# A change to a kernel

A Trainium2 kernel in raw Bass. Each change is traced through the code before it is run; then its result is given, and at the end why.

## The inputs

From the reference program:

~~~python
D_MODEL = 2048
BATCH = 1
SEQ = 256
DEPTH = 1
DEC_BATCH = 8
DEC_SEQ = 4
PAST_LEN = 256
PAGE_SIZE = 128
D_MIX = D_MODEL
CONV_CH = D_MIX // 2
CONV_W = 31
N_HEADS = 8
HEAD_DIM = (D_MIX - CONV_CH) // N_HEADS
ATT_W = N_HEADS * HEAD_DIM
ROT_DIM = HEAD_DIM // 4
ROPE_THETA = 500000.0
WINDOWS = (128, 512, 2048)
DILATIONS = (1, 4, 16)
Q_BLOCK = 128
WIN_MAX = max(WINDOWS)
ATT_SCALE = HEAD_DIM ** -0.5
IN_COLS = 2 * CONV_CH + 3 * ATT_W
N_ADA = 6
PEER_HEADS = 8
PEER_NKEYS = 128
PEER_DK = 128
PEER_TOPK = 16
N_EXPERTS = PEER_NKEYS * PEER_NKEYS
TOK_BLOCK = 128
EPS = 1e-6
kernel_name = 'hymba_conformer_dilated_peer_decode_step'
_drawn_inputs = setup_inputs
def setup_inputs(seed: int = 0) -> dict:
    key = jax.random.key(seed)
    ks = jax.random.split(key, 24)
    def nrm(k, shape, scale):
        return jax.random.normal(k, shape, jnp.float32) * scale
    lw = min(WIN_MAX, PAST_LEN)
    return {
        'x_prompt': nrm(ks[0], (BATCH, SEQ, D_MODEL), 1.0),
        'x_sample': nrm(ks[1], (DEC_BATCH, DEC_SEQ, D_MODEL), 1.0),
        'cache_k': nrm(ks[2], (DEPTH, DEC_BATCH, lw, N_HEADS, HEAD_DIM), 1.0),
        'cache_v': nrm(ks[3], (DEPTH, DEC_BATCH, lw, N_HEADS, HEAD_DIM), 1.0),
        'state_conv': nrm(ks[4], (DEPTH, DEC_BATCH, CONV_W - 1, CONV_CH), 0.5),
        'c_prompt': nrm(ks[5], (BATCH, D_MODEL), 1.0),
        'c_sample': nrm(ks[6], (DEC_BATCH, D_MODEL), 1.0),
        'w_ada': nrm(ks[7], (DEPTH, D_MODEL, N_ADA * D_MODEL), 0.1 * D_MODEL ** -0.5),
        'b_ada': nrm(ks[8], (DEPTH, N_ADA * D_MODEL), 0.01),
        'norm1_g': 1.0 + nrm(ks[9], (DEPTH, D_MODEL), 0.02),
        'w_in': nrm(ks[10], (DEPTH, D_MODEL, IN_COLS), D_MODEL ** -0.5),
        'conv_w': nrm(ks[11], (DEPTH, CONV_W, CONV_CH), CONV_W ** -0.5),
        'conv_b': nrm(ks[12], (DEPTH, CONV_CH), 0.01),
        'conv_ln_g': 1.0 + nrm(ks[13], (DEPTH, CONV_CH), 0.02),
        'conv_ln_b': nrm(ks[14], (DEPTH, CONV_CH), 0.01),
        'attn_out_g': 1.0 + nrm(ks[15], (DEPTH, N_HEADS, HEAD_DIM), 0.02),
        'w_out': nrm(ks[16], (DEPTH, D_MIX, D_MODEL), D_MIX ** -0.5),
        'norm2_g': 1.0 + nrm(ks[17], (DEPTH, D_MODEL), 0.02),
        'peer_wq': nrm(ks[18], (DEPTH, D_MODEL, PEER_HEADS * 2 * PEER_DK), D_MODEL ** -0.5),
        'peer_keys': nrm(ks[19], (DEPTH, PEER_HEADS, 2, PEER_NKEYS, PEER_DK), PEER_DK ** -0.5),
        'peer_u': nrm(ks[20], (DEPTH, N_EXPERTS, D_MODEL), D_MODEL ** -0.5),
        'peer_v': nrm(ks[21], (DEPTH, N_EXPERTS, D_MODEL), PEER_HEADS ** -0.5),
        'final_g': 1.0 + nrm(ks[22], (D_MODEL,), 0.02),
    }
def setup_inputs(seed=0):
    import zlib
    import numpy as np
    out = dict(_drawn_inputs(seed))
    spreads = {}
    factors = {'conv_b': 3.907,
     'conv_ln_g': 25.892,
     'conv_ln_b': 52.957,
     'final_g': 22.194,
     'attn_out_g': 18.397,
     'norm2_g': 14.639}
    for name, (base, spread) in spreads.items():
        noise = np.random.default_rng([zlib.crc32(name.encode()), seed]).standard_normal(out[name].shape)
        drawn = base * np.exp(spread * noise) if base else spread * noise
        out[name] = jnp.asarray(drawn.astype(out[name].dtype))
    for name, factor in factors.items():
        out[name] = (out[name] * factor).astype(out[name].dtype)
    return out
~~~

## The kernel

This version passes the check below. Parts that the changes do not touch are left out, as marked.

~~~python
from contextlib import ExitStack
import concourse.bass as bass
from concourse import mybir
F32 = mybir.dt.float32
F32R = mybir.dt.float32r
BF16 = mybir.dt.bfloat16
U32 = mybir.dt.uint32
ALU = mybir.AluOpType
ACT = mybir.ActivationFunctionType
AX_X = mybir.AxisListType.X
P = 128
D = 2048
KC = D // P
SEQ = 256
DB, DS = 8, 4
TS = DB * DS
T = SEQ + TS
# ... lines 18 to 24 left out
GW_P = HIST + SEQ
GW_S = HIST + DS
# ... lines 27 to 36 left out
ND = 208
NGT = T - ND
TBLKS = ND // TB
# ... lines 40 to 50 left out
ADA_TILES = N_ADA * D // 512
# ... lines 52 to 61 left out
Q_PEER = Q_WQ + KC // 2
CW = 32
# ... lines 64 to 84 stand in the diff
SILU_JOBS = 4
ADA_BESIDE = (0, 1, 0, 1, 0, 1, 0, 1, 0, 0)
# ... lines 87 to 98 left out
M_CP, M_NP, M_CS, M_NS, M_RC, M_RS, M_PERM = 0, 384, 768, 1056, 1344, 1632, 1920
M_N = M_PERM + P
# ... lines 101 to 106 stand in the diff
        return nc.alloc_sbuf_tensor_at(name, shape, dt, offset=offset)
    def sb(name, shape, dt=F32):
# ... lines 109 to 119 left out
    act_hl = sb("act_hl", [P, KC, 2, T], F32R)
    act_hi, act_lo = act_hl[:, :, 0, :], act_hl[:, :, 1, :]
    x_at = base[0]
# ... lines 123 to 127 left out
    rs_at = base[0]
# ... lines 129 to 133 left out
    tmp_s = sb("tmp_s", [P, 2, TS])
    small = sb("small", [P, 64])
    peer = base[0]
# ... lines 137 to 166 left out
    hF = at("hF", [P, KC, T], F32, zone + 27136)
# ... lines 168 to 192 left out
    gl_ahead = at("gl_ahead", [P, AHEAD, ND], F32, x_at)
    ahead_in = [at(f"ahead_in{k}", [P, UNIT], F32,
                   16512 + 4 * UNIT * k if k < 12 else peer + (24960, 29056, 59904, 89472)[k - 12]) for k in range(16)]
    ada_last = [at(f"ada_last{k}", [P, UNIT], F32, zone + (0 if k < 4 else 38400) + 4 * UNIT * k) for k in range(8)]
    w_first = [at(f"w_first{b}", [P, 2, 2, ND], F32R, peer + 3328 * b) for b in range(2)]
    w_rest = [at(f"w_rest{b}", [P, 2, 2, ND], F32R, peer + 6656 + 3328 * b) for b in range(PP - 1)]
    zs = [at(f"zs{b}", [P, 2, ND], F32, peer + 16640 + 1664 * b) for b in range(2)]
    gl = [at(f"gl{b}", [P, 2, ND], F32, peer + 19968 + 1664 * b) for b in range(2)]
    w_f = at("w_f", [P, 2, ND], F32, peer + 23296)
# ... lines 202 to 213 stand in the diff
    y_new = at("y_new", [P, KC, NGT], F32, peer + 76160)
    one1 = [at(f"one1_{b}", [P, 8, NK], F32, peer + 4096 * b) for b in range(2)]
    one2 = [at(f"one2_{b}", [P, 8, NK], F32, peer + 8192 + 4096 * b) for b in range(2)]
    stage = [at(f"stage{b}", [P, NK, TB], F32, peer + (51712, 16640)[b]) for b in range(2)]
    G_first = at("G_first", [P, 2, TBLKS, GI * TB], F32, peer + 76160)
    Gb = [at(f"Gb{b}", [P, TBLKS, GI * TB], F32, x_at + 6656 * b) for b in range(2)]
    i1T = at("i1T", [P, T], F32, mods_at)
    i2T = at("i2T", [P, T], F32, mods_at + 4 * T)
    gT = at("gT", [P, T], F32, mods_at + 8 * T)
    small_at = mods_at + 4 * N_ADA * KC * NC + 4 * V_CW
# ... lines 224 to 230 stand in the diff
    assert zone + 91264 <= nc.sbuf_usable_end
    ident, ones = consts[:, K_ID:K_ID + P], consts[:, K_ONE:K_ONE + P]
    iota = consts[:, K_IOTA:K_IOTA + NK]
    with ExitStack() as ctx:
        def sem(name):
            return ctx.enter_context(nc.semaphore(name))
        zb = ctx.enter_context(nc.psum_tensor("zb", [P, 4, 512], F32))
        vb = ctx.enter_context(nc.psum_tensor("vb", [P, 4, 512], F32))
# ... lines 239 to 330 left out
        w_hi_done = sem("w_hi_done")
        w_ready = sem("w_ready")
# ... lines 333 to 340 stand in the diff
        ug_in = [sem(f"ug_in{b}") for b in range(2)]
        vg_in = [sem(f"vg_in{b}") for b in range(2)]
        dots_done = sem("dots_done")
        hid_kept = sem("hid_kept")
# ... lines 345 to 360 left out
            return vb if isinstance(n, int) and (ADA_FIRST <= n < ADA_BEFORE or n >= ADA_BEFORE + ADA_MIXER) else zb
        def ahead_slot(u):
# ... lines 363 to 368 stand in the diff
            sp.wait_ge(lo_ready, 4 * q + s + 1)
            if isinstance(q, int) and q in tiles_before:
# ... lines 371 to 374 left out
        def split_hi(act, q, s):
# ... lines 376 to 381 left out
            act.activation(hi[s][:, :], raw[s][:, :], ACT.Copy).then_inc(hi_ready, 1)
        def split_lo(dve, q, s):
# ... lines 384 to 388 left out
            dve.tensor_tensor(lo[s][:, :], raw[s][:, :], hi[s][:, :].bitcast(F32), ALU.subtract) \
                .then_inc(lo_ready, 1)
        def open_unit(pe, q0, half, s, tile):
            if half == 0:
                pe.wait_ge(z_free, tile + s + 1)
            pe.wait_ge(lo_ready, 4 * (q0 + half) + s + 5)
            for j in range(8):
                k = 8 * half + j
# ... lines 397 to 415 left out
        def project(pe, q, parity, tile, after=None):
# ... lines 417 to 526 left out
        def _(pool):
            pool.memset(c_wide[:, :, :], 0.0).then_inc(zero_ready, 1)
            pool.wait_ge(x_in, 16)
            pool.tensor_tensor(sq[:, :, :], xT[:, :, :], xT[:, :, :], ALU.mult).then_inc(sq_ready, 1)
            pool.wait_ge(vecs_in, 16)
            pool.wait_ge(mods_ready, ADA_FIRST + 2)
            with pool.Fori(0, CT) as ct:
# ... lines 534 to 539 left out
                pool.tensor_tensor(out, window, taps, ALU.mult).then_inc(prod_step, 1)
                for k, n in enumerate((16, 8, 4, 2)):
                    pool.wait_ge(prod_step, 5 * ct + k + 1)
                    m = min(n, CONV_W - n)
                    pool.tensor_tensor(prod[:, :, 0:m], prod[:, :, 0:m], prod[:, :, n:n + m], ALU.add) \
                        .then_inc(prod_step, 1)
                pool.wait_ge(prod_step, 5 * ct + 5)
                pool.tensor_tensor(conv_y[:, bass.ds(ct, 1), SEQ:T].rearrange("p c t -> p t c"), prod[:, :, 0:1],
                                   prod[:, :, 1:2], ALU.add).then_inc(conv_s_done, 1)
                pool.wait_ge(conv_s_done, ct + 1)
            pool.wait_ge(z_half, CT)
            pool.dma_start(conv_out, glu[:, :, SEQ:GW]).then_inc(hist_out, 16)
# ... lines 552 to 572 left out
            for n in range(12, 32):
                if n in (12, 16):
# ... lines 575 to 577 left out
                    pool.tensor_copy(zq[:, :, :].rearrange("p h (b x) -> p h b x", x=ZB)[:, :, :, 0:DS],
                                     qkvT[:, 4 * g:4 * g + 4, SEQ:T].rearrange("p h (b s) -> p h b s", b=DB)) \
                        .then_inc(zq_ready, 1)
                load_cache(n)
            pool.wait_ge(prob_ready, len(JOBS))
# ... lines 583 to 595 stand in the diff
            def keep_block(blk):
                pool.wait_ge(g_copied, 2 * blk + 4)
# ... lines 598 to 600 left out
            for g in range(G_GROUPS):
                pool.wait_ge(g_ready, g + 1)
                for t in range(8 - ON_POOL, 8):
                    c = 8 * g + t
                    last = pool.tensor_scalar(one1[g % 2][:, t, :], iota, i1T[:, c:c + 1], gT[:, c:c + 1],
                                              ALU.is_equal, ALU.mult)
# ... lines 607 to 615 left out
            for t in range(2):
                gather(ug[t], u_rows, t, ug_in[t])
# ... lines 618 to 623 left out
            for g in range(1, NG - 1):
                if 2 <= g < NG - 2:
# ... lines 626 to 634 stand in the diff
                        if t + 2 < NGT:
                            pool.wait_ge(token_used, t + 1)
                            gather(vg[t % 2], v_rows, t + 2, vg_in[t % 2])
            pool.wait_ge(token_used, NGT)
# ... lines 639 to 643 left out
        def _(act):
# ... lines 645 to 670 left out
            def ada_out(n, b):
                act.wait_ge(row_turned, n + 1)
                act.wait_ge(ada_used, 8 * n + 8)
                rows = zb[:, b, :] if small_bank(n) is zb else vb[:, 1 + b, :]
                act.activation(ada_row[b][:, :], rows, ACT.Copy).then_inc(row_copied, 1)
            def first_tile(n, b):
                ada_out(n, b)
            def normed_hi(c, done, scale, shift):
# ... lines 679 to 684 left out
                act.activation(act_hi[:, 4 * c:4 * c + 4, :], hF[:, 4 * c:4 * c + 4, :], ACT.Copy).then_inc(h_hi, 1)
# ... lines 686 to 715 left out
            for j in range(12):
# ... lines 717 to 721 left out
                act.activation(qkvT[:, 2 * j:2 * j + 2, :], pair, ACT.Copy).then_inc(qkv_evac, 1)
# ... lines 723 to 738 left out
            def probs_out(n):
# ... lines 740 to 743 left out
                if sample:
# ... lines 745 to 747 left out
                    act.activation(pT[0:TS, 256:384], vb[0:TS, 2, 256:384], ACT.Copy).then_inc(pT_ready, 1)
                else:
                    act.activation(pT[:, :], vb[:, 2, 0:384], ACT.Copy).then_inc(pT_ready, 1)
            def attention_out(n):
                g, sample = JOBS[n]
                if sample:
                    act.wait_ge(o_rows, g + 1)
                    act.activation(o_row[:, :], vb[:, 3, 256:384], ACT.Copy).then_inc(o_rows_copied, 1)
# ... lines 756 to 760 left out
                else:
                    act.activation(oT[:, g, 0:SEQ], vb[:, 3, 0:256], ACT.Copy).then_inc(o_copied, 1)
# ... lines 763 to 768 left out
            for n in range(len(JOBS)):
# ... lines 770 to 788 left out
                if n == SILU_JOBS + 1:
                    act.wait_ge(ln_out, SILU_JOBS)
                    act.activation(act_hi[:, 0:CT, :], conv_y[:, :, :], ACT.Copy).then_inc(h_hi, 1)
# ... lines 792 to 806 left out
            for half in range(2):
                act.wait_ge(o_normed, half + 1)
                act.activation(act_hi[:, CT + 4 * half:CT + 4 * half + 4, :], oT[:, 4 * half:4 * half + 4, :], ACT.Copy) \
# ... lines 810 to 820 left out
            for j in range(KC // 2):
# ... lines 822 to 826 left out
                act.activation(hF[:, 2 * j:2 * j + 2, :], xT[:, 2 * j:2 * j + 2, :], ACT.Square).then_inc(sq_ready, 1)
# ... lines 828 to 832 left out
            root(vb[:, 0, 0:T], D, stat_ready, 2)
# ... lines 834 to 839 left out
            def score_copy(j):
# ... lines 841 to 843 left out
                act.activation(s_q[j % 2][:, :, :], vb[:, j % 2, :].rearrange("p (k d) -> p k d", k=4), ACT.Copy) \
                    .then_inc(s_copied, 1)
            for j in range(KC // 2):
                b = j % 2
                if j == 2:
# ... lines 849 to 861 stand in the diff
                    act.wait_ge(unit_used, 4 * Q_PEER + 4)
                if j == 1:
                    last_mods(ADA_LAST - 1)
                act.activation(qpT[:, 2 * j:2 * j + 2, :], zb[:, 2 * b:2 * b + 2, 0:T], ACT.Copy).then_inc(qp_copied, 1)
                if j >= 2:
                    score_copy(j - 2 if j == 2 else j - 1)
                if j == 2:
# ... lines 869 to 874 stand in the diff
                act.activation(g_exp[:, 0:hn, :], g_exp[:, 0:hn, :], ACT.Exp).then_inc(gate_out, 1)
            def picks_out(tt):
                t0, n = TOK_TILES[tt]
                act.wait_ge(picks_turned, tt + 1)
                for c, dst in enumerate((i1T, i2T, gT)):
                    act.activation(dst[:, t0:t0 + n], zb[:, 2, c * P:c * P + n], ACT.Copy) \
                        .then_inc(picks_copied, 1)
            def ahead_out(i):
# ... lines 883 to 888 stand in the diff
            for i in range(2, AHEAD_TOPK // 2):
                ahead_out(i)
# ... lines 891 to 900 left out
            def gate_block(blk, b, first):
                if not first:
                    act.wait_ge(g2_out[b], 8 * blk - 8 * b)
                for k in range(2):
                    g = 2 * blk + k
                    act.wait_ge(g_ready, g + 3)
                    rows = vb[:, 2 * k:2 * k + 2, :].rearrange("p a (t i) -> p (a t) i", t=4)
                    out = stage[b][:, :, 8 * k:8 * k + 8].rearrange("p i t -> p t i")
                    act.activation(out, rows, ACT.Copy)
                    kept = G_first[:, :, blk, :].rearrange("p b (i t) -> p b i t", t=TB)[:, :, :, 8 * k:8 * k + 8]
                    act.activation(kept, rows[:, :, 0:2 * GI].rearrange("p t (b i) -> p b i t", b=2), ACT.Copy) \
# ... lines 912 to 924 left out
            def round_w(e, pp, par):
                out = w_first[par] if pp == 0 else w_rest[pp - 1]
                act.wait_ge(w_mid, e + 1)
                act.activation(out[:, :, 0, :], w_f[:, :, :], ACT.Copy).then_inc(w_hi_done, 1)
            def weigh_hi(g, pp, par):
# ... lines 930 to 933 left out
                act.activation(out[:, :, 0, :], w_f[:, :, :], ACT.Copy).then_inc(w_hi_done, 1)
# ... lines 935 to 940 stand in the diff
                for i, t in enumerate(BATCH_ENDS):
# ... lines 942 to 944 left out
                    if i < 2 and n == token_unit(t) + 5:
                        act.wait_ge(ys_turned, i + 1)
                        act.activation(y_kept[i][:, :, :].rearrange("p k t -> p (k t)"), vb[:, 2, :], ACT.Copy) \
# ... lines 948 to 975 left out
            gelu(1)
            for c in range(7, 11):
                quad_hi(Q_PEER + c)
            round_w(2 * PP + 1, 1, 0)
            u_quad(Q_PEER + 10, 2, 2, 0)
            u_quad(Q_PEER + 11, 2, 3, 0)
            for g in range(2, NG - 1):
                body(g, g % 2)
            for c in range(2):
                quad_hi(Q_PEER + NK - 11 + c)
            def scaled(k):
                for c in range(4 * k, 4 * k + 4):
                    last = act.activation(fin[:, c, :], x2[:, c, :], ACT.Copy, scale=vecs[:, V_GF + c:V_GF + c + 1])
# ... lines 989 to 996 left out
            root(zb[:, 0, 0:T], D, stat_ready, 3)
# ... lines 998 to 1002 left out
        def _(pe):
# ... lines 1004 to 1013 left out
            def ada_quad(slots, n, b, part):
# ... lines 1015 to 1017 left out
                for s in range(4):
# ... lines 1019 to 1021 left out
                    for j in range(2):
                        k = 2 * u + j
                        rows = out[CW * (k % 4):CW * (k % 4) + CW, :]
                        done = pe.matmul(rows, c_wide[:, k, :], tile[:, 512 * j:512 * j + 512], start=(k < 4),
# ... lines 1026 to 1125 left out
            def mix_values(n, part):
# ... lines 1127 to 1149 left out
                if part:
# ... lines 1151 to 1155 left out
                    pe.transpose(vb[:, 3, 256:384], o_row[:, :], ident).then_inc(o_ready, 1)
# ... lines 1157 to 1223 left out
            for k in range(2):
                pe.matmul(vb[:, 0, 0:T], ones, hF[:, k, :], start=(k == 0), stop=False)
            pe.wait_ge(sq_ready, KC // 2 + 1)
            for k in range(KC - 2, KC):
                last = pe.matmul(vb[:, 0, 0:T], ones, hF[:, k, :], start=False, stop=(k == KC - 1))
# ... lines 1229 to 1234 left out
            def key_scores(j):
# ... lines 1236 to 1238 left out
                for hp in range(2 * j, 2 * j + 2):
# ... lines 1240 to 1243 left out
                    last = pe.matmul(vb[TS * (hp // 4):TS * (hp // 4) + TS, 3, NK * (hp % 4):NK * (hp % 4) + NK],
                                     qpT[:, hp, SEQ:T], keysT[:, hp, :], start=True, stop=True)
# ... lines 1246 to 1251 left out
            pe.wait_ge(h_split, 3)
            open_quad(pe, Q_WQ, 1, 2 * (CT + 12 + KC // 2))
# ... lines 1254 to 1274 stand in the diff
                q_pair(j)
                key_scores(j - 1)
            key_scores(KC // 2 - 1)
            def turn_picks(tt):
# ... lines 1279 to 1283 left out
                for c in range(3):
                    for g in range(groups):
                        rows = slice(n * g, n * g + n)
                        last = pe.matmul(zb[m * g:m * g + m, 2, c * P:c * P + n], picks[rows, c, 0:m],
                                         ident[rows, rows], start=True, stop=True)
                last.then_inc(picks_turned, 1)
            def ahead(c):
# ... lines 1291 to 1298 left out
                done = pe.matmul(zb[:, i % 2, 0:ND], ahead_in[ahead_slot(u)][:, P * (c % 8):P * (c % 8) + P],
                                 hF[:, k, 0:ND], start=(k == 0), stop=(k == KC - 1))
# ... lines 1301 to 1325 left out
            def u_quad(q, p, pp, n=None):
                for s in range(4):
# ... lines 1328 to 1331 left out
                    for j in range(8):
                        k = 8 * (s % 2) + j
                        w_h, w_l = hi[s][:, j * P:(j + 1) * P], lo[s][:, j * P:(j + 1) * P]
                        if k == KC - 1:
                            pe.matmul(zb[:, bank, 0:ND], w_l, act_hl[:, k, 0, 0:ND], start=False, stop=False)
                        last = pe.matmul(zb[:, bank, 0:2 * ND], w_h, act_hl[:, k, :, 0:ND], start=(k == 0), stop=(k == KC - 1))
                        if k < KC - 1:
                            last = pe.matmul(zb[:, bank, 0:ND], w_l, act_hl[:, k, 0, 0:ND], start=False, stop=False)
# ... lines 1340 to 1342 left out
            def v_blocks(q, c, par, bank, e0, e1):
                s = c % 4
                for e in range(e0, e1):
                    v_h, v_l = hi[s][:, P * e:P * e + P], lo[s][:, P * e:P * e + P]
                    w = w_first[par] if e < 2 else w_rest[e // 2 - 1]
                    if e == GI - 1:
                        pe.matmul(vb[:, bank, 0:ND], v_l, w[:, e % 2, 0, :], start=False, stop=False)
                    last = pe.matmul(vb[:, bank, 0:2 * ND], v_h, w[:, e % 2, :, :], start=(e == 0), stop=(e == GI - 1))
                    if e < GI - 1:
                        last = pe.matmul(vb[:, bank, 0:ND], v_l, w[:, e % 2, 0, :], start=False, stop=False)
                return last
            def v_unit(q, g, c, par):
# ... lines 1355 to 1373 stand in the diff
                    pe.wait_ge(ys_kept, t // TS)
                pe.wait_ge(w_col_ready, t + 1)
                pe.wait_ge(vg_in[b], 8 * (t - b) + 16)
                for j in range(4):
                    last = pe.matmul(vb[TS * j:TS * j + TS, 2, :], w_col[b][:, :], vg[b][:, 512 * j:512 * j + 512],
                                     start=(t % TS == 0), stop=(t in BATCH_ENDS))
                last.then_inc(token_used, 1)
            def turn_sums(i):
                pe.wait_ge(ys_copied, i + 1)
                for kk in range(4):
# ... lines 1384 to 1391 stand in the diff
                    if n == token_unit(t) + 4:
                        turn_sums(i)
# ... lines 1394 to 1438 left out
        def _(dve):
            steps = [0]
            def mark(ins):
                steps[0] += 1
                return ins.then_inc(dve_step, 1)
            def settle():
                dve.wait_ge(dve_step, steps[0])
# ... lines 1446 to 1488 left out
            def take_mods(n, b):
                dve.wait_ge(row_turned, n + 3)
                dve.tensor_tensor(mods[:, bass.ds(4 * n, 4), :],
                                  small_bank(n)[:, 3, 64 * b:64 * b + 4 * NC].rearrange("p (c r) -> p c r", c=4),
                                  vecs[:, bass.ds(V_ADA + 4 * n, 4)].unsqueeze(2).to_broadcast([P, 4, NC]),
                                  ALU.add).then_inc(mods_ready, 1)
# ... lines 1495 to 1539 left out
            def convolve(n0, n1):
                for n in range(n0, n1):
# ... lines 1542 to 1548 left out
                    else:
                        dve.wait_ge(conv_step, n - turn + 1)
                        dve.scalar_tensor_tensor(out, window, tap, out, ALU.mult, ALU.add).then_inc(conv_step, 1)
            for j in range(CT):
# ... lines 1553 to 1557 left out
                dve.tensor_tensor(row[:, :, HIST:GW_P], zb[:, 2 * b:2 * b + 1, 0:SEQ],
                                  sig[:, 0:SEQ].unsqueeze(1), ALU.mult).then_inc(z_half, 1)
# ... lines 1560 to 1569 left out
            def rope(head):
# ... lines 1571 to 1575 left out
                dve.tensor_tensor(r, vb[0:ROT, 0, 0:T], sin, ALU.mult).then_inc(rope_step, 1)
                dve.tensor_tensor(row, row, cos, ALU.mult).then_inc(rope_step, 1)
                dve.wait_ge(rope_step, 2 * head + 2)
                dve.tensor_tensor(row, row, r, ALU.add).then_inc(rope_done, 1)
# ... lines 1580 to 1595 left out
            def front(n):
# ... lines 1597 to 1601 left out
                dve.scalar_tensor_tensor(sc[n % 2][:, 0:width], vb[:, n % 2, 0:width], SCALE,
                                         masks[:, neg:neg + width], ALU.mult, ALU.add).then_inc(masked, 1)
# ... lines 1604 to 1633 left out
            for n in range(len(JOBS)):
# ... lines 1635 to 1644 left out
                if n == 1:
                    inverse_rms(2)
                    dve.tensor_tensor(conv_y[:, :, :], conv_y[:, :, :], over(rs[:, :], CT), ALU.mult).then_inc(ln_z, 1)
# ... lines 1648 to 1659 left out
            for half in range(2):
                split_lo(dve, Q_OUT + 1, half)
                dve.wait_ge(inv_spread, half + 1)
# ... lines 1663 to 1666 left out
            for half in range(2):
                dve.wait_ge(h_hi, 6 + half)
                dve.wait_ge(o_normed, 1 + half)
# ... lines 1670 to 1672 left out
            def residual(j, b, used):
# ... lines 1674 to 1688 left out
                dve.tensor_tensor(x, x, tmp_s[:, :, :], ALU.add).then_inc(x1_tile, 1)
# ... lines 1690 to 1692 left out
            with dve.Fori(1, KC // 4) as m:
                for b in range(2):
# ... lines 1695 to 1699 left out
                    dve.tensor_tensor(hF[:, 0:2, :], hF[:, 0:2, :], hF[:, bass.ds(2 * j - 2, 2), :], ALU.add) \
# ... lines 1701 to 1703 left out
            for c in range(4):
                ks = slice(4 * c, 4 * c + 4)
                mark(dve.tensor_tensor(hF[:, ks, :], xT[:, ks, :], over(rs[:, :], 4), ALU.mult))
                settle()
# ... lines 1708 to 1711 left out
            def best_rows(rows, src, k):
                for r, row in rows:
                    mark(dve.max(sv[:, row, 0:8], src[:, r, :]))
                settle()
                for r, row in rows:
# ... lines 1717 to 1720 left out
                for r, row in rows:
                    mark(dve.max(sv[:, row, 8:16], s_work[:, r, :]))
                settle()
                for r, row in rows:
                    mark(dve.max_index(si_u[:, row, 8:16], sv[:, row, 8:16], s_work[:, r, :]))
                settle()
# ... lines 1727 to 1729 left out
            for j in range(KC // 2):
                if j >= 3:
# ... lines 1732 to 1753 stand in the diff
                dve.sem_inc(z_free, 2)
            for j in range(KC // 2 - 2, KC // 2):
# ... lines 1756 to 1759 left out
            for tt, hn in enumerate(TOPK_HEADS):
# ... lines 1761 to 1763 left out
                mark(dve.tensor_tensor(cand[:, 0:hn, 0:16], first[:, :, 0:1].to_broadcast([P, hn, TOPK]), second, ALU.add))
                mark(dve.tensor_tensor(cand[:, 0:hn, 16:72].rearrange("n h (a b) -> n h a b", a=7),
                                       first[:, :, 1:8].unsqueeze(3).to_broadcast([P, hn, 7, 8]),
                                       second[:, :, 0:8].unsqueeze(2).to_broadcast([P, hn, 7, 8]), ALU.add))
                mark(dve.tensor_tensor(cand[:, 0:hn, 72:80], first[:, :, 8:16], second[:, :, 0:1].to_broadcast([P, hn, 8]),
                                       ALU.add))
                settle()
# ... lines 1771 to 1774 left out
                settle()
# ... lines 1776 to 1778 left out
                settle()
                for h in range(hn):
                    mark(dve.max(fv[:, h, 8:16], c_work[:, h, :]))
                settle()
                for h in range(hn):
                    mark(dve.max_index(fi3[:, h, 8:16], fv[:, h, 8:16], c_work[:, h, :]))
                dve.tensor_tensor(g_exp[:, 0:hn, :], fv[:, 0:hn, :], fv[:, 0:hn, 0:1].to_broadcast([P, hn, TOPK]),
                                  ALU.subtract).then_inc(gate_in, 1)
                settle()
# ... lines 1788 to 1790 left out
                settle()
                mark(dve.tensor_copy(f_t[:, 0:n], f_au[:, 0:n]))
                mark(dve.tensor_copy(f_r[:, 0:n], f_bu[:, 0:n]))
                settle()
                mark(dve.scalar_tensor_tensor(f_9[:, 0:n], f_t[:, 0:n], 9.0, f_r[:, 0:n], ALU.is_equal, ALU.mult))
                mark(dve.tensor_scalar(f_0[:, 0:n], f_t[:, 0:n], 1.0, 0.0, ALU.subtract, ALU.max))
# ... lines 1797 to 1821 left out
                dve.tensor_tensor(picks[:, 2, 0:hn * TOPK].rearrange("n (h k) -> n h k", h=hn), g_exp[:, 0:hn, :],
                                  small[:, H:H + hn].unsqueeze(2).to_broadcast([P, hn, TOPK]), ALU.mult) \
                    .then_inc(picks_ready, 1)
            dve.wait_ge(mods_ready, ADA_TILES + 2)
            mark(dve.tensor_scalar(m_g5[:, :, :], m_g5[:, :, :], 1.0, None, ALU.add))
            dve.wait_ge(picks_copied, 3 * 3)
            mark(dve.scalar_tensor_tensor(e_f[:, :], i1T[:, ND:T], float(NK), i2T[:, ND:T], ALU.mult, ALU.add))
            settle()
            dve.tensor_copy(idx[:, :], e_f[:, :]).then_inc(idx_ready, 1)
            for g in range(G_GROUPS):
                b = g % 2
                dve.wait_ge(g_ready, g + 1)
                for t in range(8 - ON_POOL):
                    c = 8 * g + t
                    dve.tensor_scalar(one1[b][:, t, :], iota, i1T[:, c:c + 1], gT[:, c:c + 1], ALU.is_equal, ALU.mult)
                dve.tensor_tensor(one2[b][:, :, :], over(iota, 8),
                                  i2T[:, 8 * g:8 * g + 8].unsqueeze(2).to_broadcast([P, 8, NK]),
                                  ALU.is_equal).then_inc(one_ready, 1)
            def add_halves(q, p, pp):
                b = pp % 2
                dve.wait_ge(unit_used, 4 * q + 8)
                halves = zb[:, 2 * b:2 * b + 2, 0:2 * ND].rearrange("p e (h t) -> p e t h", h=2)
                dve.tensor_reduce(zs[b][:, :, :], halves, AX_X, ALU.add).then_inc(z_sum, 1)
            def weigh(e, pp, par, gates_wait):
# ... lines 1846 to 1858 left out
                dve.tensor_tensor(w_f[:, :, :].rearrange("p e (b t) -> p e b t", t=TB),
                                  values.rearrange("p e (b t) -> p e b t", t=TB), gates, ALU.mult).then_inc(w_mid, 1)
            def weigh_lo(e, pp, par):
                out = w_first[par] if pp == 0 else w_rest[pp - 1]
                dve.wait_ge(w_hi_done, e + 1)
# ... lines 1864 to 1879 stand in the diff
                    dve.wait_ge(token_used, t - 1)
                dve.tensor_scalar(w_col[t % 2][:, :], iota[:, 0:TS], consts[:, K_IOTA + t % TS:K_IOTA + t % TS + 1],
                                  w_s[:, t:t + 1], ALU.is_equal, ALU.mult).then_inc(w_col_ready, 1)
            def residual_gathered():
                dve.wait_ge(ys_turned, 3)
                dve.wait_ge(x1_in, 16)
                for j in range(4):
                    out = y_new[:, 4 * j:4 * j + 4, :]
                    for i, n in enumerate((TS, SEQ - ND - TS)):
# ... lines 1889 to 1898 stand in the diff
                mark(dve.tensor_tensor(x2[:, :, ND:T], x2[:, :, ND:T], y_new[:, :, :], ALU.add))
            def beside(n):
# ... lines 1901 to 1909 stand in the diff
                    dve.wait_ge(hid_gelu, i + 1)
                    dve.tensor_tensor(w_s[:, 8 * i:8 * i + 8], hid_s[:, 8 * i:8 * i + 8],
                                      gT[:, ND + 8 * i:ND + 8 * i + 8], ALU.mult).then_inc(w_s_ready, 1)
                for t in tokens_at(n + 2):
                    column(t)
                if n == token_unit(NGT - 1) + 14:
                    residual_gathered()
                if LAST_QUADS <= n < LAST_QUADS + 8:
                    k = 2 * (n - LAST_QUADS)
                    mark(dve.tensor_tensor(acc[:, k:k + 2, 0, :], acc[:, k:k + 2, 0, :], acc[:, k:k + 2, 1, :], ALU.add))
                if n >= LAST_QUADS + 8:
                    settle()
                    for k in range(4 * (n - LAST_QUADS - 8), 4 * (n - LAST_QUADS - 7)):
                        mark(dve.scalar_tensor_tensor(x2[:, k, 0:ND], acc[:, k, 0, :], m_g5[:, k, 0:1], x2[:, k, 0:ND],
                                                      ALU.mult, ALU.add))
# ... lines 1925 to 1933 left out
            def add_sums(q, g, c):
                dve.wait_ge(unit_used, 4 * q + c % 4 + 5)
                dve.tensor_tensor(acc[:, c, :, :], acc[:, c, :, :],
                                  vb[:, c % 2, 0:2 * ND].rearrange("p (h t) -> p h t", h=2), ALU.add).then_inc(vb_free, 1)
# ... lines 1938 to 1976 left out
            for c in range(KC):
# ... lines 1978 to 1991 left out
                if c in (9, 13):
# ... lines 1993 to 1996 left out
                    dve.tensor_tensor(sq[:, k, :], sq[:, k, :], sq[:, k + 1, :], ALU.add).then_inc(sq_added, 1)
            inverse_rms(5)
            for k in range(4):
                dve.wait_ge(fin_scaled, k + 1)
                rows = fin[:, 4 * k:4 * k + 4, :]
                dve.tensor_tensor(rows, rows, over(rs[:, :], 4), ALU.mult).then_inc(y_ready, 1)
_OUTS = [("y", (P, KC, T)), ("k", (P, H, T)), ("v", (P, H, T)), ("conv", (P, CT, GW - SEQ))]
def kernel(**a):
# ... lines 2005 to 2008 left out
    def channels(x, *rest):
# ... lines 2010 to 2026 left out
    for at, v in ((V_G1, a["norm1_g"]), (V_G2, a["norm2_g"]), (V_GF, a["final_g"]), (V_LNG, a["conv_ln_g"]),
                  (V_LNB, a["conv_ln_b"]), (V_CB, a["conv_b"]), (V_AG, a["attn_out_g"]), (V_ADA, b_ada)):
# ... lines 2029 to 2082 left out
~~~

## The check

Each version is built for the chip and then run in the instruction-level simulator with its race detector on. The run must end, and the outputs must be finite and agree with the reference within bounds. A version can fail by a data race, a semaphore race, a deadlock, NaN or inf, wrong values, a read of memory that it has not written, or a refusal by the build. The simulator fills memory that was never written with NaN and refuses most reads of bytes that still belong to an earlier tile.

## Change 1, to the kernel above

~~~diff
--- before.py
+++ after.py
@@ -64,21 +64,21 @@
 KV_PAIRS = 3 * H // 2
 G_GROUPS = ND // 8
 AHEAD_BESIDE_G = KC * (AHEAD - AHEAD_TOPK)
-NR = 64
-NT = NGT - NR
-ROWS = 2 * NR
+ROW_LEAD = 8
 BATCH_ENDS = (TS - 1, 2 * TS - 1, NGT - 1)
 def chunk_unit(c):
-    return 53 * c // 48 - 8
+    return 53 * (2 * c + 1) // 48 - 8
 def token_unit(t):
     return 42 + 21 * t // 5 + 6 * (t // TS)
 LAST_QUADS = 32 * (NG - 3) - 12
 def chunks_at(n):
-    return [c for c in range(4 * NGT) if chunk_unit(c) == n]
+    return [c for c in range(2 * NGT) if chunk_unit(c) == n]
+def rows_at(n):
+    return [t for t in range(4, NGT) if chunk_unit(2 * t) - ROW_LEAD == n]
 def tokens_at(n):
     return [t for t in range(NGT) if token_unit(t) == n]
 def batches_at(n, delay):
-    return [i for i in range(NGT // 8) if chunk_unit(32 * i + 31) + delay == n]
+    return [i for i in range(NGT // 8) if chunk_unit(16 * i + 15) + delay == n]
 ON_POOL = 2
 ZB = TS + DS
 JOBS = [(0, 0), (0, 1), (1, 0), (2, 0), (3, 0), (1, 1), (4, 0), (5, 0), (6, 0), (7, 0)]
@@ -101,6 +101,7 @@
 def layer_kernel(nc, xT_d, cT_d, glu0_d, w_ada_d, w_in_d, w_out_d, w_q_d, keys_d, u_d, v_d, u_rows, v_rows, ck_d, cv_d,
                  vecs_d, consts_d, masks_d, y_d, k_out, v_out, conv_out):
     spill_d = nc.dram_tensor("x1_spill", [P, KC * T], F32).ap()
+    h_rows_d = nc.dram_tensor("h_rows", [NGT, D], F32).ap()
     gates_d = nc.dram_tensor("gates", [TBLKS, P, NK * TB], F32).ap()
     base = [16512]
     def at(name, shape, dt, offset):
@@ -202,12 +203,8 @@
     acc = at("acc", [P, KC, 2, ND], F32, peer + 24960)
     ug = [at(f"ug{b}", [P, D], F32, peer + 51584 + 8192 * b) for b in range(2)]
     vg = [at(f"vg{b}", [P, D], F32, peer + 76160 + 8192 * b) for b in range(2)]
-    h_rows = [at(f"h_rows{b}", [ROWS, 2, 512], F32R, (x_at + 14336, peer + 67968)[b]) for b in range(2)]
-    h_tail = at("h_tail", [P, 512], F32R, peer + 72064)
-    twice = at("twice", [P, KC, 2, NT], F32, peer + 74112)
-    pick = at("pick", [ROWS, NR], F32R, peer + 96768)
-    pick_tail = at("pick_tail", [P, 4, NT], F32R, peer + 97024)
-    lo_rows = at("lo_rows", [P, 1], F32, peer + 97280)
+    h_rows = [at(f"h_rows{b}", [NGT, 2, 512], F32, (x_at + 14336, peer + 67968)[b]) for b in range(2)]
+    h_wide = [at(f"h_wide{b}", [P, 1024], F32, (x_at + 14336, peer + 67968)[b]) for b in range(2)]
     ys = at("ys", [P, 512], F32, peer + 74112)
     y_kept = [at(f"y_kept{b}", [P, 4, P], F32, peer + 92544 + 2048 * b) for b in range(2)]
     x2 = at("x2", [P, KC, T], F32, peer + 51584)
@@ -224,7 +221,7 @@
     idx = at("idx", [P, NGT], U32, small_at)
     hid_s = at("hid_s", [P, NGT], F32, small_at + 384)
     w_s = at("w_s", [P, NGT], F32, small_at + 768)
-    hid_4 = at("hid_4", [P, 64], F32, rs_at)
+    hid_2 = at("hid_2", [P, 32], F32, rs_at)
     w_col = [at(f"w_col{b}", [P, TS], F32, rs_at + 256 + 128 * b) for b in range(2)]
     e_f = at("e_f", [P, NGT], F32, rs_at + 512)
     fin = at("fin", [P, KC, T], F32, x_at)
@@ -333,8 +330,8 @@
         vb_free = sem("vb_free")
         hs_turned = sem("hs_turned")
         hs_copied = sem("hs_copied")
-        hs_split = sem("hs_split")
-        twice_ready = sem("twice_ready")
+        rows_out = sem("rows_out")
+        row_in = [sem(f"row_in{r}") for r in range(4)]
         spread = sem("spread")
         ys_kept = sem("ys_kept")
         idx_ready = sem("idx_ready")
@@ -363,6 +360,8 @@
             if u >= 2 * AHEAD - 4:
                 return 12 + u % 4
             return u if u < 4 else (8 if (u - 4) % 8 < 4 else 4) + u % 4
+        def h_row(t):
+            return act_hl[32 * (t % 4):32 * (t % 4) + 1, :, :, ND:ND + 64].bitcast(F32)
         def over(ap, n):
             return ap.unsqueeze(1).to_broadcast([ap.shape[0], n, ap.shape[1]])
         def load(sp, q, s, dst_src):
@@ -583,13 +582,21 @@
             pool.dma_start(keysT[:, :, :], keys_d).then_inc(keys_in, 16)
             pool.wait_ge(h_split, 3)
             pool.dma_start(spill_d, xT[:, :, :].rearrange("p k t -> p (k t)")).then_inc(spilled, 16)
-            pool.wait_ge(hs_turned, 1)
-            pool.tensor_copy(twice[:, :, :, :], hF[:, :, ND + NR:T].unsqueeze(2).to_broadcast([P, KC, 2, NT])) \
-                .then_inc(twice_ready, 1)
+            for b in range(2):
+                pool.wait_ge(hs_copied, b + 1)
+                pool.dma_start(h_rows_d[:, 1024 * b:1024 * b + 1024],
+                               h_rows[b][:, :, :].rearrange("t j d -> t (j d)")).then_inc(rows_out, 16)
             def gather(dst, rows_d, t, done):
                 pool.indirect_dma_start(out=dst[:, :], out_offset=None, in_=rows_d,
                                         in_offset=bass.IndirectOffsetOnAxis(ap=idx[:, t:t + 1], axis=0)) \
                     .then_inc(done, 16)
+            def spread_half(c):
+                t, j = c // 2, c % 2
+                pool.wait_ge(row_in[t % 4], 16 * (t // 4) + 16)
+                if c >= 2:
+                    pool.wait_ge(dots_done, c - 1)
+                pool.partition_broadcast(h_wide[j][:, :], h_row(t)[:, 8 * j:8 * j + 8].rearrange("p k h d -> p (k h) d"),
+                                         channels=P).then_inc(spread, 1)
             def load_gates(g):
                 src = gates_d[:, :, GI * TB * g:GI * TB * (g + 1)].rearrange("b p x -> p b x")
                 pool.dma_start(Gb[g % 2][:, :, :], src).then_inc(gates_in[g % 2], 16)
@@ -626,9 +633,11 @@
                     pool.wait_ge(w_ready, PP * g + PP)
                     load_gates(g + 2)
                 for n in range(32 * (g - 2), 32 * (g - 1)):
+                    for c in chunks_at(n + 2):
+                        spread_half(c)
                     for c in chunks_at(n):
-                        t = c // 4
-                        if c % 4 == 3 and t + 2 < NGT:
+                        t = c // 2
+                        if c % 2 and t + 2 < NGT:
                             pool.wait_ge(dots_done, c + 1)
                             gather(ug[t % 2], u_rows, t + 2, ug_in[t % 2])
                     for t in tokens_at(n):
@@ -849,13 +858,8 @@
                     act.wait_ge(spilled, 16)
                     act.wait_ge(hs_turned, 1)
                     for b2 in range(2):
-                        act.activation(h_rows[b2][:, :, :], vb[:, 2 * b2:2 * b2 + 2, :], ACT.Copy).then_inc(hs_copied, 1)
-                    for r in (0, NR):
-                        last = act.activation(pick[r:r + NR, :], ident[r:r + NR, r:r + NR], ACT.Copy)
-                    last.then_inc(hs_copied, 1)
-                if j == 3:
-                    act.wait_ge(hs_turned, 2)
-                    act.activation(h_tail[:, :], vb[:, 2, :], ACT.Copy).then_inc(hs_copied, 1)
+                        act.activation(h_rows[b2][:, :, :], vb[0:NGT, 2 * b2:2 * b2 + 2, :], ACT.Copy) \
+                            .then_inc(hs_copied, 1)
                 if j < KC // 2 - 1:
                     next_hi(Q_WQ, j)
                 else:
@@ -869,6 +873,11 @@
                     score_copy(1)
             score_copy(KC // 2 - 1)
             act.activation(s_s[:, :, :], vb[:, 3, :].rearrange("p (k d) -> p k d", k=4), ACT.Copy).then_inc(s_copied, 1)
+            def row_load(t):
+                if t >= 4:
+                    act.wait_ge(spread, 2 * (t - 4) + 2)
+                act.dma_start(h_row(t).rearrange("p k h d -> p (k h) d"),
+                              h_rows_d[t:t + 1, :].rearrange("t (c d) -> t c d", d=64)).then_inc(row_in[t % 4], 16)
             def gate_exp(tt):
                 hn = TOPK_HEADS[tt]
                 act.wait_ge(gate_in, tt + 1)
@@ -883,6 +892,9 @@
                 act.wait_ge(ahead_used, 2 * i + 2)
                 act.activation(gl_ahead[:, i, :], zb[:, i % 2, 0:ND], ACT.Gelu).then_inc(ahead_gelu, 1)
             act.wait_ge(spilled, 16)
+            act.wait_ge(rows_out, 32)
+            for t in range(4):
+                row_load(t)
             for i in range(2):
                 ahead_out(i)
             gate_exp(0)
@@ -935,6 +947,8 @@
             def keep_sums():
                 act.activation(ys[:, :], vb[:, 2, :], ACT.Copy).then_inc(ys_copied, 1)
             def beside(n):
+                for t in rows_at(n):
+                    row_load(t)
                 for i in batches_at(n, 3):
                     act.wait_ge(hid_kept, i + 1)
                     act.activation(hid_s[:, 8 * i:8 * i + 8], hid_s[:, 8 * i:8 * i + 8], ACT.Gelu).then_inc(hid_gelu, 1)
@@ -1254,21 +1268,12 @@
             pe.wait_ge(h_ready, 8)
             pe.wait_ge(mods_ready, ADA_TILES + 2)
             for k in range(KC):
-                for r in (0, NR):
-                    last = pe.matmul(vb[r:r + NR, k // 4, P * (k % 4):P * (k % 4) + P], hF[:, k, ND:ND + NR], ident,
-                                     start=True, stop=True)
+                last = pe.matmul(vb[0:NGT, k // 4, P * (k % 4):P * (k % 4) + P], hF[:, k, ND:T], ident,
+                                 start=True, stop=True)
             last.then_inc(hs_turned, 1)
-            def turn_tail():
-                pe.wait_ge(twice_ready, 1)
-                for k in range(KC):
-                    j, kk = k // 4, k % 4
-                    last = pe.matmul(vb[2 * NT * j:2 * NT * j + 2 * NT, 2, P * kk:P * kk + P],
-                                     twice[:, k, :, :].rearrange("p s t -> p (s t)"), ident, start=True, stop=True)
-                last.then_inc(hs_turned, 1)
             pe.wait_ge(keys_in, 16)
             q_pair(2)
-            pe.wait_ge(hs_split, 2)
-            turn_tail()
+            pe.wait_ge(hs_copied, 2)
             key_scores(0)
             key_scores(1)
             for j in range(3, KC // 2):
@@ -1355,19 +1360,6 @@
                 pe.wait_ge(vb_free, KC * g + c + 1)
                 pe.wait_ge(lo_ready, 4 * q + c % 4 + 5)
                 v_blocks(q, c, par, c % 2, 0, GI).then_inc(unit_used, 1)
-            def spread_row(c):
-                if c == 0:
-                    pe.wait_ge(hs_copied, 3)
-                else:
-                    pe.wait_ge(dots_done, c)
-                t, j = c // 4, c % 4
-                if t < NR:
-                    one, rows = pick[:, t:t + 1], h_rows[j // 2][:, j % 2, :]
-                else:
-                    if c == 4 * NR:
-                        pe.wait_ge(hs_split, 3)
-                    one, rows = pick_tail[:, j, t - NR:t - NR + 1], h_tail[:, :]
-                pe.matmul(vb[:, 3, :], one.to_broadcast([P, P]), rows, start=True, stop=True).then_inc(spread, 1)
             def value_token(t):
                 b = t % 2
                 if t and t % TS == 0:
@@ -1384,8 +1376,6 @@
                     last = pe.transpose(vb[:, 2, P * kk:P * kk + P], ys[:, P * kk:P * kk + P], ident)
                 last.then_inc(ys_turned, 1)
             def beside(n):
-                for c in chunks_at(n):
-                    spread_row(c)
                 for t in tokens_at(n):
                     value_token(t)
                 for i, t in enumerate(BATCH_ENDS):
@@ -1732,22 +1722,6 @@
                     best_keys(j - 3 if j == 3 else j - 2)
                 if j == 3:
                     best_keys(1)
-                if j == 2:
-                    for b2 in range(2):
-                        dve.wait_ge(hs_copied, b2 + 1)
-                        rest = h_rows[b2][NR:ROWS, :, :]
-                        dve.tensor_tensor(rest, vb[NR:ROWS, 2 * b2:2 * b2 + 2, :], rest.bitcast(F32), ALU.subtract) \
-                            .then_inc(hs_split, 1)
-                    sides = ident.rearrange("p (j s t) -> p s j t", j=4, s=2)
-                    mark(dve.tensor_tensor(pick_tail[:, :, :], sides[:, 1], sides[:, 0], ALU.subtract))
-                    settle()
-                    mark(dve.tensor_reduce(lo_rows[:, :], pick_tail[:, :, :].bitcast(F32).rearrange("p j t -> p (j t)"),
-                                           AX_X, ALU.max))
-                if j == 3:
-                    settle()
-                    dve.wait_ge(hs_copied, 4)
-                    dve.scalar_tensor_tensor(h_tail[:, :], vb[:, 2, :], lo_rows[:, 0:1], h_tail[:, :].bitcast(F32),
-                                             ALU.mult, ALU.subtract).then_inc(hs_split, 1)
                 if j < KC // 2 - 1:
                     next_lo(Q_WQ, j)
                 dve.wait_ge(qp_copied, j + 1)
@@ -1864,16 +1838,16 @@
                 dve.tensor_tensor(out[:, :, 1, :], w_f[:, :, :], out[:, :, 0, :].bitcast(F32), ALU.subtract) \
                     .then_inc(w_ready, 1)
             def dot(c):
-                t, j = c // 4, c % 4
+                t, j = c // 2, c % 2
                 b = t % 2
                 if j == 0:
                     dve.wait_ge(ug_in[b], 8 * (t - b) + 16)
-                if c >= 64 and c % 32 == 0:
-                    dve.wait_ge(hid_kept, c // 32 - 1)
+                if c >= 32 and c % 16 == 0:
+                    dve.wait_ge(hid_kept, c // 16 - 1)
                 dve.wait_ge(spread, c + 1)
-                u = ug[b][:, 512 * j:512 * j + 512]
-                dve.tensor_tensor_reduce(u, u, vb[:, 3, :], 1.0, 0.0, ALU.mult, ALU.add, hid_4[:, c % 64:c % 64 + 1]) \
-                    .then_inc(dots_done, 1)
+                u = ug[b][:, 1024 * j:1024 * j + 1024]
+                dve.tensor_tensor_reduce(u, u, h_wide[j][:, :], 1.0, 0.0, ALU.mult, ALU.add,
+                                         hid_2[:, c % 32:c % 32 + 1]).then_inc(dots_done, 1)
             def column(t):
                 dve.wait_ge(w_s_ready, t // 8 + 1)
                 if t >= 2:
@@ -1889,10 +1863,11 @@
                         mark(dve.tensor_tensor(out[:, :, TS * i:TS * i + n], y_kept[i][:, :, TS * j:TS * j + n],
                                                m_g5[:, 4 * j:4 * j + 4, 0:1].to_broadcast([P, 4, n]), ALU.mult))
                     last = vb[:, 2, :].rearrange("p (k t) -> p k t", k=4)
-                    for i, y in enumerate((y_kept[1][:, :, TS * j + NT:TS * j + TS], last[:, :, TS * j:TS * j + NT])):
+                    half = NGT - 2 * TS
+                    for i, y in enumerate((y_kept[1][:, :, TS * j + half:TS * j + TS], last[:, :, TS * j:TS * j + half])):
                         gate = m_g5[:, 4 * j:4 * j + 4, 1 + DB // 2 * i:1 + DB // 2 * i + DB // 2]
-                        at_t = SEQ - ND + NT * i
-                        mark(dve.tensor_tensor(out[:, :, at_t:at_t + NT].rearrange("p k (b s) -> p k b s", s=DS),
+                        at_t = SEQ - ND + half * i
+                        mark(dve.tensor_tensor(out[:, :, at_t:at_t + half].rearrange("p k (b s) -> p k b s", s=DS),
                                                y.rearrange("p k (b s) -> p k b s", s=DS),
                                                gate.unsqueeze(3).to_broadcast([P, 4, DB // 2, DS]), ALU.mult))
                 settle()
@@ -1901,9 +1876,9 @@
                 for c in chunks_at(n):
                     dot(c)
                 for i in batches_at(n, 0):
-                    dve.wait_ge(dots_done, 32 * i + 32)
+                    dve.wait_ge(dots_done, 16 * i + 16)
                     dve.tensor_reduce(hid_s[:, 8 * i:8 * i + 8],
-                                      hid_4[:, 32 * (i % 2):32 * (i % 2) + 32].rearrange("p (t j) -> p t j", j=4),
+                                      hid_2[:, 16 * (i % 2):16 * (i % 2) + 16].rearrange("p (t j) -> p t j", j=2),
                                       AX_X, ALU.add) \
                         .then_inc(hid_kept, 1)
                 for i in batches_at(n, 6):
~~~

### Trace

1. Hunks in order.
 - Constants: `NR`, `NT` and `ROWS` go and `ROW_LEAD = 8` comes. Chunks drop from 4 to 2 per token. `rows_at` is new and `batches_at` is re-based.
 - A DRAM tensor `h_rows` [80, 2048] is added.
 - SBUF: `h_rows` becomes [80,2,512] F32. `h_wide` shares its two addresses. `h_tail`, `twice`, `pick`, `pick_tail` and `lo_rows` go. `hid_4` becomes `hid_2`.
 - Semaphores: `hs_split` and `twice_ready` go, `rows_out` and `row_in[4]` come.
 - `h_row(t)` places a row in `act_hl` columns 208..271, on partition 32*(t%4).
 - Pool writes the rows to DRAM and gains `spread_half`.
 - Act copies only `vb[0:NGT]` and gains `row_load`.
 - PE does one matmul per k and loses `turn_tail` and `spread_row`.
 - DVE loses the splits. `dot` reads `h_wide`, the reduce is over two parts, and `half` replaces `NT`.

2. Index arithmetic. Old c=319 gives 53*319//48-8 = 344, and new c=159 gives 53*319//48-8 = 344. Old batch key 32i+31 and new 2*(16i+15)+1 = 32i+31 agree, so batches stay at the same units. First chunk: 53//48-8 = -7. Pool starts at g=1 with n from -32, so `chunks_at(n + 2)` meets c=0 at n=-9. Last spread: n=342, below 416. `half` = 80-64 = 16, the old `NT`. These close.

3. Turning the rows. `vb[0:NGT, k // 4, ...]` has 80 output partitions from 0, with stationary `hF[:, k, ND:T]` [128,80] and moving `ident` [128,128]. Each matmul has start=True and its own 128 columns. The PSUM page of the Trainium skill says start clears bits and not data, and nothing accumulates here, so four columns blocks per bank survive. Act copies banks 0-1 and 2-3 after `hs_turned` 1 and raises `hs_copied` to 2. PE waits `hs_copied, 2` before `key_scores(0)` refills the banks. The DVE readers of these banks are gone with their waits. Closed.

4. Can that exchange deadlock? Pool issues `keysT` and the spill before waiting on `hs_copied`. Act waits `spilled` and `hs_turned`. PE raises `hs_turned` before `keys_in` and before `q_pair(2)`. No cycle.

5. DRAM round trip. Two DMAs of [80,1024] each raise `rows_out` by 16, and act waits 32, the full sum of both, before reading `h_rows_d`. An intermediate value cannot satisfy it. Row layout: k stride 2T and h stride T merge to 32 runs of 64 = 2048 elements. The slice `8*j:8*j+8` is 8*2*64 = 1024 elements, the matching half, d from 1024*j, which agrees with `ug[b][:, 1024 * j:...]`.

6. Is `act_hl` free there when `row_load(0)` writes? The q projections read all T columns. Act has passed `unit_used, 4 * Q_PEER + 4` and the last `score_copy` before it loads, so those PE reads have completed. Later `u_quad` reads `act_hl[:, k, 0, 0:ND]` or `[:, k, :, 0:ND]`, columns 0..207, while the rows sit in 208..271. The bytes are disjoint.

7. Slot reuse, t=4: `rows_at` n = 53*17//48-8-8 = 2. It waits `spread` 2, so chunks 0 and 1 have been broadcast. Pool's wait is `row_in[0]` 16 for t=0 and 32 for t=4. t=79: slot 3, wait 16*19+16 = 320, load after `spread` 152 (chunks 150, 151 of t=75). Only one DMA is in flight per `row_in` semaphore, so no early increments mix.

8. `h_wide[j]` reuse: chunk c waits `dots_done` c-1, meaning dot c-2 is done, the last reader of the same half. c=2 waits 1, c=159 waits 158. The first write over `h_rows[b]` bytes comes after `row_in`, which came after `rows_out` 32. The addresses: x_at+14336..18432 lies above `Gb` (13312), and peer+67968..72064 lies between `ug` (ending 67968) and `ys` (74112). `x2` at peer+51584..70016 overlaps `h_wide[1]` and also `ug`. Its load line is left out, but any load must already follow the last dot on `ug[1]`, which is also the last reader of `h_wide[1]`.

9. `hid_2`: c%32 slots with batch halves of 16. c=32 waits `hid_kept` 1, so batch 0 is reduced. c=144 waits 8. The DVE reduce waits its own `dots_done` 16i+16. Size is 128 bytes, below `w_col` at +256. Closed.

10. Operand legality. `dot` now reads two SBUF inputs, both starting at partition 0, so the quadrant hazard of the VectorE page does not arise. GpSimd touches only SBUF. `partition_broadcast` takes a [1,16,64] source on partition 0, 32, 64 or 96 and a [128,1024] destination of equal count. The Trainium skill does not say how this instruction restricts its source partition. The DMA side writes F32 into a bitcast view, with no cast.

11. Does Pool now hold up DVE? `spread_half(c)` runs two units ahead of `dot(c)`. Within a unit Pool spreads n+2 first, then waits `dots_done, c + 1` for the dot at n, whose spread is already issued. `token_used, t + 1` depends on PE unit n and a `column` issued at n-2. Neither forms a cycle. At the head of g, Pool waits `w_ready, PP * g + PP`, so dots from unit 32(g-2)+2 onward need group g fully weighed. Old gathers tolerated about five units there. Where DVE finishes the last pair of g is in lines left out. The `act` prologue places the last `u_quad` of group 2 just before `body(2)`, and a complete v unit needs all eight weights, so weighing at the very start of a body fits. No printed line shows a cycle, and the question stays open.

12. Does act stall? `row_load(t)` at n waits for a spread about nine units behind it, in an earlier part of Pool's order. Act's needed splits and roundings for those units precede it in its own stream. No cycle.

13. Weighing. No race, wrong index or semaphore miscount appears. Remaining risks are the left-out weighing order against Pool's `w_ready` wait, which could hang, and the rules of `partition_broadcast`. The riskiest new access is the DMA into live `act_hl`, closed by `unit_used, 4 * Q_PEER + 4` and the 0:ND reads. The forecast is a pass.

Verdict before the run: it passes the check (chance of passing: 68 in 100).

### Result

The version failed with a data race.

~~~text
RaceCondition: Serialization hazard (Pool instruction with Q7 core 2 reading SBUF partitions 32-47 then Pool instruction with Q7 core 0 reading SBUF partitions 32-47): the earlier instruction completes at semaphore $220 >= 16 and engine Pool has only waited for $220 >= 0 when the current instruction issues; two Q7 cores both reading, or both writing, the same 16 SBUF partitions at the same time can corrupt data and hang the Pool engine (seen on trn2 hardware). Make the Pool engine wait for the earlier instruction's completion before it issues the current one.
Earlier instruction:
I-1664 :  PL DMACopy out=[dt.float32@vg0_195_set:[[2048, 128], [1, 2048]]] in=[dt.float32@in_v_rows_set:[[2048, 16384], [1, 2048]], dt.uint32@idx_218_set:[[80, 128], [1, 1]], R[Pool_last_index_1662]] queue=qPoolDynamic mode=Copy oob_is_err=True cce_op=AluOpType.bypass single_packet=False ant_dge_precooked=False  update:S[vg_in0]+=16
Current instruction:
I-1674 :  PL PartitionBroadcast wait:S[dots_done]>=1 out=[dt.float32@h_wide0_199_set:[[1024, 128], [1, 1024]]] in=[dt.float32@act_hl_69_set+295120:[[9216, 1], [288, 16], [1, 64]]] isa_opcode=240 verify=True op_name=PartitionBroadcast _channels=128  update:S[spread]++1
~~~

## Trying a fix

The message pairs the gather into `vg[0]` (`vg_in0`, complete at 16, Pool having waited for 0) with the broadcast waiting `dots_done` >= 1. That is `c = 2`, so `t = 1`, and `h_row` starts at partition 32. Q7 cores count from an operand's start, so core 0 reads partitions 32-47 there, while core 2 reads them for `idx`. The new row placement `32 * (t % 4)` with `spread_half` set this off. Later `ug` and `vg` gathers meet the same slip, and so does a gather issued behind an off-zero broadcast. A repair that keeps this row placement has to order both ways, by completion waits or an explicit drain. Moving all rows to partition 0 would leave the `act_hl` columns room for one row, 8192 of 10240 bytes, and break the four-slot lead; waits keep it.

~~~diff
--- before.py
+++ after.py
@@ -587,8 +587,13 @@
                 pool.dma_start(h_rows_d[:, 1024 * b:1024 * b + 1024],
                                h_rows[b][:, :, :].rearrange("t j d -> t (j d)")).then_inc(rows_out, 16)
+            gathers_open = []
+            off_zero = [0]
             def gather(dst, rows_d, t, done):
+                if off_zero[0]:
+                    pool.wait_ge(spread, off_zero[0])
                 pool.indirect_dma_start(out=dst[:, :], out_offset=None, in_=rows_d,
                                         in_offset=bass.IndirectOffsetOnAxis(ap=idx[:, t:t + 1], axis=0)) \
                     .then_inc(done, 16)
+                gathers_open.append((done, 8 * (t - t % 2) + 16))
             def spread_half(c):
                 t, j = c // 2, c % 2
@@ -596,4 +601,8 @@
                 if c >= 2:
                     pool.wait_ge(dots_done, c - 1)
+                if t % 4:
+                    while gathers_open:
+                        pool.wait_ge(*gathers_open.pop(0))
+                    off_zero[0] = c + 1
                 pool.partition_broadcast(h_wide[j][:, :], h_row(t)[:, 8 * j:8 * j + 8].rearrange("p k h d -> p (k h) d"),
                                          channels=P).then_inc(spread, 1)
~~~

Every off-zero broadcast now follows the completion of all gathers issued through `gather`, and every gather follows the last off-zero broadcast. Each wait names work Pool has already issued, so it adds no cycle. The left-out first `vg` gathers likely use the same helper. Remaining risks are an earlier Pool compute instruction reading from partition 0 without a completion wait, the left-out `w_ready` order, and a fault the first message hid. Passing is somewhat likelier than not. Chance of passing: 60 in 100.

The patched version passed the check.

The patched version passed, though not on a chip. The run shows that with waits in both directions the check finds no such pair, and it shows no hang from them. The patch cures the fault and keeps four row slots. It gives up the overlap of gathers in flight with broadcasts from partitions 32, 64 and 96. The forecast guessed at the left-out first `vg` gathers; the pass fits that guess. No run tested the wait inside `gather` alone.

## Why change 1 failed

The deciding rule is that two Q7 cores must not both read, or both write, the same 16 partitions at the same time, and it comes from the message. The GPSIMD page of the Trainium skill adds that a core may start the next Pool instruction while other cores still run the last. Before the change, PE spread the row in `spread_row`, so no broadcast of these rows stood on Pool's queue. On silicon, says the message, such a pair can corrupt data and hang the Pool engine.

The trace in hindsight. Step 10 went wrong. It noted a source "on partition 0, 32, 64 or 96", took a nonzero start partition to be a question of legality only, and did not ask which Q7 core reads it. Step 7 followed the four slots for reuse alone, and step 11 followed Pool's order for deadlock alone; neither set the broadcast beside Pool's unfinished gathers. Step 13 carried the omission into a false summary, "No race, wrong index or semaphore miscount appears", and called the DMA into `act_hl` the riskiest new access.

The printed code had the pieces: `gather` reads `idx[:, t:t + 1]` over all partitions and signals only `done`, while `spread_half` waited on `row_in` and `dots_done` alone.

The hang left open in step 11 did not occur in the patched version, whose run ended. The recounted numbers of steps 2 and 7 hold.

To carry over. When a change adds or moves a Pool instruction and the operands on Pool's queue do not all start at the same partition, work out which Q7 core touches each 16 partitions, and compare that with every earlier Pool instruction, gathers included, whose completion Pool has not waited for. The fault is a pair in which different cores both read, or both write, the same 16 partitions. Then make the same comparison for the Pool instructions that follow it.
